# A change to a kernel

A Trainium2 kernel in raw Bass. Each change is traced through the code before it is run; then its result is given, and at the end why.

## The inputs

From the reference program:

~~~python
D_MODEL = 1024
BATCH = 1
SEQ = 256
DEPTH = 2
GRID_W = 64
CTX_LEN = 256
D_INNER = 2 * D_MODEL
SSD_WIDTH = D_INNER // 2
SSD_HEAD_DIM = 64
SSD_HEADS = SSD_WIDTH // SSD_HEAD_DIM
SSD_GROUPS = 2
SSD_STATE = 128
SSD_TAPS = 5
SSD_CHUNK = 128
CONF_WIDTH = D_INNER // 4
CONF_TAPS = 31
SC_WIDTH = D_INNER // 4
SC_TAPS = 3
D_FF = 2816
N_MOD = 9
MACARON_WEIGHT = 0.5
EPS = 1e-6
GN = SSD_GROUPS * SSD_STATE
XBC_WIDTH = SSD_WIDTH + 2 * GN
SSD_IN = XBC_WIDTH + 2 * SSD_HEADS
IN_WIDTH = SSD_IN + SSD_WIDTH + 2 * CONF_WIDTH + 3 * SC_WIDTH
kernel_name = "hybrid_ssd_conformer_shortconv_dit_block"
_drawn_inputs = setup_inputs
def setup_inputs(seed: int = 0) -> dict:
    key = jax.random.key(seed)
    ks = iter(jax.random.split(key, 32))
    nrm = lambda shape, s: jax.random.normal(next(ks), shape, jnp.float32) * s
    L = DEPTH
    dt0 = jnp.exp(jax.random.uniform(next(ks), (L, 2, SSD_HEADS), jnp.float32, np.log(1e-3), np.log(1e-1)))
    return {
        'x': nrm((BATCH, SEQ, D_MODEL), 1.0),
        'c': nrm((BATCH, D_MODEL), 1.0),
        'ctx': nrm((BATCH, CTX_LEN, D_MODEL), 1.0),
        'c_ctx': nrm((D_MODEL,), 1.0),
        'w_mod': nrm((L, D_MODEL, N_MOD * D_MODEL), D_MODEL ** -0.5),
        'b_mod': nrm((L, N_MOD * D_MODEL), 0.02),
        'norm_pre': 1.0 + nrm((L, 3, D_MODEL), 0.05),
        'norm_post': 1.0 + nrm((L, 3, D_MODEL), 0.05),
        'ffn_w_gate': nrm((L, 2, D_MODEL, D_FF), D_MODEL ** -0.5),
        'ffn_w_up': nrm((L, 2, D_MODEL, D_FF), D_MODEL ** -0.5),
        'ffn_w_down': nrm((L, 2, D_FF, D_MODEL), D_FF ** -0.5),
        'w_in': nrm((L, D_MODEL, IN_WIDTH), D_MODEL ** -0.5),
        'ssd_conv_w': nrm((L, SSD_TAPS, XBC_WIDTH), SSD_TAPS ** -0.5),
        'ssd_conv_b': nrm((L, XBC_WIDTH), 0.02),
        'ssd_dt_bias': dt0 + jnp.log(-jnp.expm1(-dt0)),
        'ssd_a_log': jnp.log(jax.random.uniform(next(ks), (L, 2, SSD_HEADS), jnp.float32, 1.0, 16.0)),
        'ssd_d': 1.0 + nrm((L, SSD_HEADS), 0.1),
        'ssd_norm': 1.0 + nrm((L, SSD_WIDTH), 0.05),
        'conf_conv_w': nrm((L, CONF_TAPS, CONF_WIDTH), CONF_TAPS ** -0.5),
        'conf_conv_b': nrm((L, CONF_WIDTH), 0.02),
        'conf_ln_g': 1.0 + nrm((L, CONF_WIDTH), 0.05),
        'conf_ln_b': nrm((L, CONF_WIDTH), 0.02),
        'sc_conv_w': nrm((L, SC_TAPS, SC_WIDTH), SC_TAPS ** -0.5),
        'sc_conv_b': nrm((L, SC_WIDTH), 0.02),
        'w_out': nrm((L, D_INNER, D_MODEL), D_INNER ** -0.5),
    }
def setup_inputs(seed=0):
    import zlib
    import numpy as np
    out = dict(_drawn_inputs(seed))
    spreads = {}
    factors = {'ssd_conv_b': 7.398,
     'ssd_d': 6.263,
     'ssd_norm': 3.129,
     'conf_conv_b': 8.0,
     'conf_ln_g': 5.852,
     'conf_ln_b': 35.163,
     'sc_conv_b': 7.854,
     'ctx': 4.19}
    for name, (base, spread) in spreads.items():
        noise = np.random.default_rng([zlib.crc32(name.encode()), seed]).standard_normal(out[name].shape)
        drawn = base * np.exp(spread * noise) if base else spread * noise
        out[name] = jnp.asarray(drawn.astype(out[name].dtype))
    for name, factor in factors.items():
        out[name] = (out[name] * factor).astype(out[name].dtype)
    return out
~~~

## The kernel

This version passes the check below. Parts that the changes do not touch are left out, as marked.

~~~python
from contextlib import ExitStack
import concourse.bass as bass
from concourse import mybir
F32 = mybir.dt.float32
F32R = mybir.dt.float32r
BF16 = mybir.dt.bfloat16
ALU = mybir.AluOpType
ACT = mybir.ActivationFunctionType
P = 128
CTX = 256
TOK = 512
TT = TOK // P
# ... lines 13 to 17 left out
class Signal:
    def __init__(self, sem):
        self.sem, self.base, self.count = sem, 0, 0
    def inc(self, n=1):
        self.count += n
        return self.sem
    def at(self, k):
        return k + self.base if not isinstance(k, int) or k > 0 else self.base
    def landed(self, k):
        return 16 * k + self.base
    def own(self, but=0):
        return self.count - but
class Kern:
# ... lines 31 to 33 left out
    def loop(self, eng, first, end):
        return CountedLoop(self, eng, first, end)
class CountedLoop:
    def __init__(self, K, eng, first, end):
        self.K, self.trips, self.fori = K, end - first, eng.Fori(first, end)
    def __enter__(self):
        self.before = [s.count for s in self.K.signals]
# ... lines 41 to 51 left out
def weight_hi(K, act, panel_k, slot, half, kn, nth):
    act.wait_ge(K.raw_full[slot].sem, K.raw_full[slot].landed(panel_k))
    act.wait_ge(K.half_done.sem, K.half_done.at(nth - 1))
    ins = K.nc.scalar.activation(K.wh[:, half, 0:kn, :], K.raw[:, slot, 0:kn, half * P:half * P + P],
                                              ACT.Copy)
    ins.then_inc(K.hi_done.inc(), 1)
def weight_lo(K, dve, slot, half, kn, nth):
    dve.wait_ge(K.hi_done.sem, K.hi_done.at(nth + 1))
    ins = K.nc.vector.tensor_tensor(K.wl[:, half, 0:kn, :], K.raw[:, slot, 0:kn, half * P:half * P + P],
                                                 r32(K.wh[:, half, 0:kn, :]), ALU.subtract)
    ins.then_inc(K.lo_done.inc(), 1)
def product_half(K, pe, bank, half, kn, xh, xl, tok, first, last, nth, ready=None):
    t0, tn = tok
    pe.wait_ge(K.lo_done.sem, K.lo_done.at(nth + 1))
    for k in range(kn):
# ... lines 67 to 69 left out
        K.nc.tensor.matmul(bank[:, 0:tn], K.wh[:, half, k, :], h, start=first and k == 0, stop=False)
        K.nc.tensor.matmul(bank[:, 0:tn], K.wh[:, half, k, :], l, start=False, stop=False)
        ins = K.nc.tensor.matmul(bank[:, 0:tn], K.wl[:, half, k, :], h, start=False, stop=last and k == kn - 1)
    ins.then_inc(K.half_done.inc(), 1)
def load_mod(K, sp, w_mod, q, panel):
    sp.wait_ge(K.mod_lo.sem, K.mod_lo.at(2 * panel))
    sp.dma_start(K.raw_mod[:, :, :], panel_src(w_mod, 0, 8, P * q)).then_inc(K.mod_full.inc(16), 16)
def mod_hi(K, act, h, parity, panel):
    act.wait_ge(K.mod_full.sem, K.mod_full.landed(panel + 1))
    act.wait_ge(K.mod_mm.sem, K.mod_mm.at(h))
    ins = K.nc.scalar.activation(K.mod_split[:, 0], K.raw_mod[:, :, parity * P:parity * P + P], ACT.Copy)
    ins.then_inc(K.mod_hi_done.inc(), 1)
def mod_lo(K, dve, h, parity):
    dve.wait_ge(K.mod_hi_done.sem, K.mod_hi_done.at(h + 1))
    ins = K.nc.vector.tensor_tensor(K.mod_split[:, 1], K.raw_mod[:, :, parity * P:parity * P + P],
                                                r32(K.mod_split[:, 0]), ALU.subtract)
    ins.then_inc(K.mod_lo.inc(), 1)
def mod_mm(K, pe, h, parity, panel, split):
    pe.wait_ge(K.mod_lo.sem, K.mod_lo.at(h + 1))
    pe.wait_ge(K.mod_row.sem, K.mod_row.at(panel))
    for k in range(8):
        cond = K.cond[:, 4 * k:4 * k + P]
# ... lines 92 to 108 stand in the diff
    bias = K.par[:, layer, 0, bass.ds(q, 2)].unsqueeze(2).to_broadcast([P, 2, 2])
    ins = K.nc.vector.tensor_tensor(K.mod[:, layer, bass.ds(q, 2), :],
                                                  K.bank[7][:, 0:4].rearrange("p (q s) -> p q s", s=2), bias, ALU.add)
    ins.then_inc(K.mod_evac.inc(), 1)
def stats_pe(K, pe, src, tok, j, n, nth):
    pe.wait_ge(K.sq_ready.sem, K.sq_ready.at(nth + 1))
    for t in range(tok[1] // P):
        ins = K.nc.tensor.matmul(K.bank[5][:, t:t + 1], src[:, t * P:t * P + P], K.ones[:, 0:1],
                                 start=j == 0 and t == 0, stop=j == n - 1, skip_group_check=True)
    ins.then_inc(K.stat_done.inc(), 1)
def rstd_dve(K, dve, tok, width, stats, nth):
    n = tok[1] // P
    dve.wait_ge(K.stat_done.sem, K.stat_done.at(stats))
    ins = K.nc.vector.tensor_scalar(K.ms[:, 0:n], K.bank[5][:, 0:n], 1.0 / width, EPS, ALU.mult, ALU.add)
    ins.then_inc(K.dve_step.inc(), 1)
    dve.wait_ge(K.dve_step.sem, K.dve_step.own())
    K.nc.vector.reciprocal(K.ms[:, 0:n], K.ms[:, 0:n]).then_inc(K.ms_ready.inc(), 1)
    dve.wait_ge(K.rstd_ready.sem, K.rstd_ready.at(nth))
    ins = K.nc.vector.tensor_tensor(
              K.diag[:, 0:n, :], K.ident[:, :].unsqueeze(1).to_broadcast([P, n, P]),
              K.rstd[:, 0:n].unsqueeze(2).to_broadcast([P, n, P]), ALU.mult)
# ... lines 130 to 137 left out
    ins = K.nc.tensor.matmul(K.bank[6][:, 0:n], K.ones[:, :],
                                           K.diag[:, 0:n // P, :].rearrange("p t n -> p (t n)"), start=True, stop=True)
# ... lines 140 to 145 left out
        ins = K.nc.scalar.activation(K.sq[:, j % 2, 0:tn], K.res[:, j, t0:t0 + tn], ACT.Square)
# ... lines 147 to 154 left out
def prenorm_act(K, act, layer, which, tok, un_buf, uh):
    t0, tn = tok
    weight_hi(K, act, 0, 0, 0, 8, 0)
    for j in range(8):
# ... lines 159 to 166 left out
        act.wait_ge(K.act_step.sem, K.act_step.own())
        K.nc.scalar.activation(uh[:, j, t0:t0 + tn], un[:, 0:tn], ACT.Copy).then_inc(K.uh_ready.inc(), 1)
        if j == 4:
            weight_hi(K, act, 0, 0, 1, 8, 1)
def prenorm_dve(K, dve, layer, which, tok, un_buf, uh, ul):
    t0, tn = tok
    nc = K.nc
    def normed(j):
        dve.wait_ge(K.ul_ready.sem, K.ul_ready.own())
        ins = nc.vector.tensor_tensor(un_buf[:, j % 2, 0:tn], K.res[:, j, t0:t0 + tn], K.bank[6][:, 0:tn], ALU.mult)
        ins.then_inc(K.un_ready.inc(), 1)
    scale = K.mod[:, layer, 8 * (3 * which + 1):8 * (3 * which + 2), :]
    nc.vector.tensor_scalar(K.gain[:, :, :], scale, 1.0, None, ALU.add).then_inc(K.dve_step.inc(), 1)
    dve.wait_ge(K.dve_step.sem, K.dve_step.own())
    g = K.par[:, layer, 0, 72 + 8 * which:80 + 8 * which].unsqueeze(2).to_broadcast([P, 8, 2])
    nc.vector.tensor_tensor(K.gain[:, :, :], K.gain[:, :, :], g, ALU.mult).then_inc(K.dve_step.inc(), 1)
    dve.wait_ge(K.dve_step.sem, K.dve_step.own())
# ... lines 184 to 189 left out
        ins = nc.vector.tensor_tensor(ul[:, j, t0:t0 + tn], un_buf[:, j % 2, 0:tn], r32(uh[:, j, t0:t0 + tn]), ALU.subtract)
# ... lines 191 to 193 left out
def post_gain_dve(K, dve, layer, which, weight):
# ... lines 195 to 197 left out
    dve.wait_ge(K.dve_step.sem, K.dve_step.own())
    g = K.par[:, layer, 0, 96 + 8 * which:104 + 8 * which].unsqueeze(2).to_broadcast([P, 8, 2])
    nc.vector.tensor_tensor(K.pgain[:, :, :], K.pgain[:, :, :], g, ALU.mult).then_inc(K.pgain_ready.inc(), 1)
def post_tile_act(K, act, bank, j, tok, y, stats):
# ... lines 202 to 205 left out
    for s in range(2):
        if s * CTX >= t0:
            a = s * CTX - t0
            ins = K.nc.scalar.activation(y[:, j, a:a + CTX], bank[:, a:a + CTX], ACT.Copy, scale=K.pgain[:, j, s:s + 1])
    ins.then_inc(K.y_ready.inc(), 1)
def residual_dve(K, dve, tok, y, stats, nth):
# ... lines 212 to 215 left out
    for j in range(9):
        if j < 8:
            K.nc.vector.tensor_tensor(y[:, j, 0:tn], y[:, j, 0:tn], K.bank[6][:, 0:tn], ALU.mult).then_inc(K.dve_step.inc(), 1)
        if j > 0:
            i = j - 1
            dve.wait_ge(K.dve_step.sem, K.dve_step.own(j < 8))
            ins = K.nc.vector.tensor_tensor(K.res[:, i, t0:t0 + tn], K.res[:, i, t0:t0 + tn], y[:, i, 0:tn], ALU.add)
            ins.then_inc(K.res_ready.inc(), 1)
class OutProduct:
    def __init__(self, K, w, parts, order, xh, xl, tok, xtok, y, halves, panels, stats, norms, norm_follows, mods=0,
                 mod_h=0, mod_layer=0, mod_q=0):
        self.K, self.w, self.parts, self.xh, self.xl, self.tok, self.xtok, self.y = K, w, parts, xh, xl, tok, xtok, y
        self.order = order
        self.halves, self.panels, self.stats, self.norms = halves, panels, stats, norms
        self.mods, self.mod_h, self.mod_layer, self.mod_q = mods, mod_h, mod_layer, mod_q
        self.norm_follows = norm_follows
        self.kstart = [sum(parts[:n]) for n in range(len(parts))]
        self.n_panels = len(order)
        self.first = [p == min(q for q in range(len(order)) if order[q][0] == order[p][0]) for p in range(len(order))]
        self.last = [p == max(q for q in range(len(order)) if order[q][0] == order[p][0]) for p in range(len(order))]
    def src(self, p):
        pair, part = self.order[p]
        return panel_src(self.w, self.kstart[part], self.parts[part], 2 * P * pair), self.parts[part]
    def sp(self, sp, following):
        K = self.K
        for p in range(self.n_panels):
            if p < self.mods // 2:
                load_mod(K, sp, K.w_mod[self.mod_layer], self.mod_q + 2 * p, self.mod_h // 2 + p)
            if p + 2 < self.n_panels:
                src, kn = self.src(p + 2)
            elif p + 2 - self.n_panels < len(following):
                src, kn = following[p + 2 - self.n_panels]
# ... lines 248 to 251 left out
    def pe(self, pe, bank_free, before, ready):
        K, n = self.K, 0
        for p, (pair, part) in enumerate(self.order):
            k0 = self.kstart[part]
            for half in range(2):
                j = 2 * pair + half
                if self.first[p] and pair >= 2:
                    pe.wait_ge(K.y_ready.sem, K.y_ready.at(j - 3))
                elif self.first[p]:
                    bank_free(pair)
                before(n)
                product_half(K, pe, K.bank[2 * (pair % 2) + half], half, self.parts[part], lambda k: self.xh(k0 + k),
                             lambda k: self.xl(k0 + k), self.xtok, self.first[p], self.last[p], self.halves + n,
                             ready.get(n))
                h = self.mod_h + n
                if n < self.mods:
                    mod_mm(K, pe, h, half, h // 2, K.mod_split)
                if half == 1 and 2 <= h and n <= self.mods:
                    mod_fold(K, pe, h // 2 - 1)
                if self.last[p] and pair >= 1:
                    stats_pe(K, pe, K.sq[:, half, :], self.tok, j - 2, 8, self.stats + j - 2)
                n += 1
        if self.mods:
            mod_fold(K, pe, (self.mod_h + self.mods) // 2 - 1)
        for j in (6, 7):
            stats_pe(K, pe, K.sq[:, j % 2, :], self.tok, j, 8, self.stats + j)
        rstd_pe(K, pe, self.tok, self.norms)
        if self.norm_follows:
            next_rms_pe(K, pe, self.tok, self.stats + 8, self.norms + 1)
    def act(self, act, skip=0):
        K = self.K
        for n in range(2 * self.n_panels + 2):
            p, half, h = n // 2, n % 2, self.mod_h + n
            if skip <= n < 2 * self.n_panels:
                weight_hi(K, act, self.panels + p // 2, p % 2, half, self.parts[self.order[p][1]], self.halves + n)
            if n == 0:
# ... lines 288 to 295 stand in the diff
                post_tile_act(K, act, K.bank[2 * (j // 2 % 2) + j % 2], j, self.tok, self.y, self.stats)
        rstd_act(K, act, self.tok, self.norms)
        if self.norm_follows:
            next_rms_act(K, act, self.tok, self.stats + 8, self.norms + 1)
    def dve(self, dve, skip=0):
        K = self.K
        for n in range(2 * self.n_panels + 1):
            p, half, h = n // 2, n % 2, self.mod_h + n
            if skip <= n < 2 * self.n_panels:
# ... lines 305 to 310 stand in the diff
            for back in (2, 1):
                self.mod_out(dve, (self.mod_h + self.mods) // 2 - back)
        residual_dve(K, dve, self.tok, self.y, self.stats + 8, self.norms)
        if self.norm_follows:
            next_rms_dve(K, dve, self.tok, self.stats + 8, self.norms + 1)
    def mod_out(self, dve, panel):
        mod_out(self.K, dve, self.mod_layer, self.mod_q + 2 * panel - self.mod_h, panel)
def feed_forward(K, layer, which, tok, mod_layer, mod_q, mods_loop, mods_down, following):
    nc = K.nc
    ff = which // 2
    w_gate, w_up, w_down = K.w_gate[layer, ff], K.w_up[layer, ff], K.w_down[layer, ff]
# ... lines 322 to 325 left out
    with ExitStack() as mem:
        tag = f"{layer}{which}"
        if mods_loop or mods_down:
# ... lines 329 to 338 left out
        out = OutProduct(K, w_down, (8, 8, FT - 16), [(pair, part) for pair in range(4) for part in range(3)], lambda k: hh[:, k, :], lambda k: hl[:, k, :], tok, (0, tn), y,
                         4 * pairs, pairs, 0, 1, bool(following), mods_down, 4 * pairs if mods_loop else 0, mod_layer,
                         mod_q + (4 * pairs if mods_loop else 0))
        block = mem.enter_context(nc.Block(no_gpsimd_drain=True))
        @block.sync
        def _(sp):
            def next_panels(i, gate, up):
                sp.wait_ge(K.lo_done.sem, K.lo_done.at(4 * i + 2))
                load_panel(K, sp, 0, *gate)
                if mods_loop:
# ... lines 349 to 351 left out
            if mods_loop:
                load_mod(K, sp, w_mod, mod_q, 0)
            with K.loop(sp, 0, pairs - 1) as i:
                next_panels(i, (panel_src(w_gate, 0, 8, 2 * P * i + 2 * P), 8), (panel_src(w_up, 0, 8, 2 * P * i + 2 * P), 8))
                if mods_loop:
# ... lines 357 to 360 left out
        def _(pe):
            def trip(i, first):
                for half in range(4):
                    if half % 2 == 0:
                        pe.wait_ge((K.silu_done, K.prod_done)[half // 2].sem, (K.silu_done, K.prod_done)[half // 2].at(2 * i))
                    product_half(K, pe, K.bank[half], half % 2, 8, lambda k: uh[:, k, :], lambda k: ul[:, k, :], tok,
                                 True, True, 4 * i + half, (K.ul_ready, 0) if first and half == 0 else None)
                    if mods_loop:
                        mod_mm(K, pe, 4 * i + half, half % 2, 2 * i + half // 2, K.mod_split)
                        if half % 2 and not (first and half == 1):
                            mod_fold(K, pe, 2 * i - 1 + half // 2)
# ... lines 372 to 379 left out
        def _(act):
            prenorm_act(K, act, layer, which, tok, sil, uh)
            def hidden_hi(f, at):
                act.wait_ge(K.prod_done.sem, K.prod_done.at(f + 1))
                ins = nc.scalar.activation(hh[:, bass.ds(f, 1), :].rearrange("p a n -> p (a n)"), hf[:, at, 0:tn], ACT.Copy)
                ins.then_inc(K.hh_done.inc(), 1)
            def silu(i, j):
                act.wait_ge(K.half_done.sem, K.half_done.at(4 * i + j + 1))
                act.wait_ge(K.prod_done.sem, K.prod_done.at(2 * i + j - 1))
                nc.scalar.activation(sil[:, j, 0:tn], K.bank[j][:, 0:tn], ACT.Silu).then_inc(K.silu_done.inc(), 1)
            def mod(i, n):
                if mods_loop:
                    mod_hi(K, act, 4 * i + n, n % 2, 2 * i + n // 2)
            def trip(i, first, last):
                if not first:
# ... lines 395 to 410 stand in the diff
                else:
                    weight_hi(K, act, pairs, 0, 0, out.parts[0], 4 * pairs)
                mod(i, 3)
                hidden_hi(2 * i, 0)
            trip(0, True, False)
            with K.loop(act, 1, pairs - 1) as i:
                trip(i, False, False)
            trip(pairs - 1, False, True)
            weight_hi(K, act, pairs, 0, 1, out.parts[0], 4 * pairs + 1)
            hidden_hi(FT - 1, 1)
            out.act(act, skip=2)
        @block.vector
        def _(dve):
            prenorm_dve(K, dve, layer, which, tok, sil, uh, ul)
            def product(i, j):
                dve.wait_ge(K.silu_done.sem, K.silu_done.at(2 * i + j + 1))
                dve.wait_ge(K.half_done.sem, K.half_done.at(4 * i + 2 + j + 1))
                ins = nc.vector.tensor_tensor(hf[:, j, 0:tn], sil[:, j, 0:tn], K.bank[2 + j][:, 0:tn], ALU.mult)
                ins.then_inc(K.prod_done.inc(), 1)
            def hidden_lo(f, at):
                dve.wait_ge(K.hh_done.sem, K.hh_done.at(f + 1))
                h = bass.ds(f, 1)
                ins = nc.vector.tensor_tensor(hl[:, h, :].rearrange("p a n -> p (a n)"), hf[:, at, 0:tn],
                                                           r32(hh[:, h, :]).rearrange("p a n -> p (a n)"), ALU.subtract)
                ins.then_inc(K.hl_done.inc(), 1)
# ... lines 436 to 441 stand in the diff
                if not first:
                    weight_lo(K, dve, 0, 1, 8, 4 * i + 1)
                mod(i, 0, first)
                if not first:
                    hidden_lo(2 * i - 1, 1)
                weight_lo(K, dve, 1, 0, 8, 4 * i + 2)
                mod(i, 1, first)
                weight_lo(K, dve, 1, 1, 8, 4 * i + 3)
                mod(i, 2, first)
                if not last:
                    weight_lo(K, dve, 0, 0, 8, 4 * i + 4)
                else:
                    weight_lo(K, dve, 0, 0, out.parts[0], 4 * pairs)
                mod(i, 3, first)
# ... lines 456 to 462 left out
            weight_lo(K, dve, 0, 1, out.parts[0], 4 * pairs + 1)
# ... lines 464 to 474 left out
HALVES = [(kind, 2 * pair + half) for kind, pair in
          (("gate", 0), ("value", 0), ("gate", 1), ("value", 1), ("z", 0), ("z", 1), ("z", 2), ("z", 3),
           ("sc_c", 0), ("sc_h", 0), ("sc_b", 0), ("sc_c", 1), ("sc_h", 1), ("sc_b", 1),
           ("xbc", 0), ("xbc", 1), ("xbc", 2), ("xbc", 3), ("xbc", 4), ("xbc", 5)) for half in range(2)]
# ... lines 479 to 481 left out
NH = len(HALVES)
# ... lines 483 to 491 left out
def project(K, M, layer, last, following):
# ... lines 493 to 496 left out
    with ExitStack() as mem:
        def sb(name, shape, dt=F32):
            return mem.enter_context(nc.sbuf_tensor(f"{name}_{layer}", shape, dt))
# ... lines 500 to 513 left out
        def _(sp):
            src = K.w_in[layer][:, DT0:DT0 + 32].rearrange("(k p) n -> p k n", p=P)
            sp.dma_start(wdt[:, :, :], src).then_inc(K.dtw_in.inc(16), 16)
            for p in range(NH // 2):
                panel = w_in_panel(K, layer, p + 2) if p + 2 < NH // 2 else following[p + 2 - NH // 2]
                sp.wait_ge(K.lo_done.sem, K.lo_done.at(2 * p + 2))
                load_panel(K, sp, p % 2, *panel)
# ... lines 521 to 553 left out
        def _(act):
            prenorm_act(K, act, layer, 1, FULL, acc, uh)
            act.wait_ge(K.pads_zero.sem, K.pads_zero.at(5))
            for n in range(NH + 2):
                if 2 <= n < NH:
                    weight_hi(K, act, n // 4, n // 2 % 2, n % 2, 8, n)
                if n == 2:
                    act.wait_ge(K.dtw_in.sem, K.dtw_in.at(16))
                    nc.scalar.activation(wdh[:, :, :], wdt[:, :, :], ACT.Copy).then_inc(K.dtw_hi.inc(), 1)
# ... lines 563 to 587 left out
                elif kind == "sc_c":
                    act.wait_ge(K.dve_read.sem, K.dve_read.at(reads(n - 6, "dve")))
                    ins = nc.scalar.activation(gate[:, tile % 2, 0:pn], bank[:, 0:pn], ACT.Copy)
# ... lines 591 to 594 left out
                elif kind == "xbc":
                    if tile >= 2:
                        act.wait_ge(K.xbc_conv.sem, K.xbc_conv.at(tile - 1))
                    ins = nc.scalar.activation(bpad[:, tile % 2, :, 2:2 + CTX],
                                                             bank[:, :].rearrange("p (s n) -> p s n", s=2), ACT.Copy)
# ... lines 600 to 608 left out
        def _(dve):
            def taps(tensors, weights, bias, steps, signal=None):
                for k in steps:
                    for i, (out, src) in enumerate(tensors):
                        if k == 0:
                            ins = nc.vector.tensor_scalar(out, src(k), weights(k), bias, ALU.mult, ALU.add)
                        else:
                            dve.wait_ge(K.dve_step.sem, K.dve_step.own(len(tensors) - 1 - (i if signal else 0)))
                            ins = nc.vector.scalar_tensor_tensor(out, src(k), weights(k), out, ALU.mult, ALU.add)
# ... lines 618 to 624 left out
            for n in range(NH + 2):
# ... lines 626 to 632 left out
                if n >= 2:
# ... lines 634 to 637 left out
                    if kind in ("value", "sc_h"):
                        dve.wait_ge(K.act_read.sem, K.act_read.at(reads(n - 4, "act")))
                        for s in seqs:
# ... lines 641 to 652 left out
                            if s == 0:
                                ins.then_inc(K.dve_step.inc(), 1)
                                dve.wait_ge(K.dve_step.sem, K.dve_step.own())
                        ins.then_inc(K.dve_read.inc(), 1)
                    elif kind == "sc_b":
                        j, buf = tile, tile % 2
                        dve.wait_ge(K.dve_read.sem, K.dve_read.own())
# ... lines 660 to 663 left out
                        dve.wait_ge(K.dve_step.sem, K.dve_step.own())
                        ins = nc.vector.tensor_tensor(M.ys[:, j, p0:p0 + pn], M.ys[:, j, p0:p0 + pn], bank[:, 0:pn], ALU.mult)
                        ins.then_inc(K.dve_read.inc(), 1)
                if n == 23:
                    dve.wait_ge(K.dt_raw.sem, K.dt_raw.at(1))
                    bias = K.dtb[:, layer, :].unsqueeze(1).to_broadcast([P, TT, 32])
                    ins = nc.vector.tensor_tensor(M.dt[:, :, :], K.bank[4][:, 0:P].rearrange("p (t h) -> p t h", t=TT), bias, ALU.add)
# ... lines 671 to 677 left out
                if n == LN_CENTRE:
                    dve.wait_ge(K.mean_ready.sem, K.mean_ready.at(1))
                    for t in range(GRP_T):
                        ins = nc.vector.scalar_tensor_tensor(conf[:, t, p0:p0 + pn], K.bank[7][:, 0:pn], -1.0 / (GRP_T * P),
                                                                             conf[:, t, p0:p0 + pn], ALU.mult, ALU.add)
# ... lines 683 to 690 left out
                if n >= 2 and HALVES[n - 2][0] == "xbc":
# ... lines 692 to 699 left out
                    dve.wait_ge(K.dve_step.sem, K.dve_step.own())
                    ins = nc.vector.scalar_tensor_tensor(view, bpad[:, t % 2, :, k:k + CTX], par[:, 2, 12 * k + t:12 * k + t + 1],
                                                                       view, ALU.mult, ALU.add)
                    ins.then_inc(K.xbc_conv.inc(), 1)
    K.end_phase()
HEADS, HD, GH = 16, 64, 8
CHUNKS = 2
class ScanPlan:
# ... lines 708 to 712 left out
    def prev(seq, c, d):
        first = c == 0 if d == 0 else c == 1
        if first:
            return None if seq == 0 else "init"
        return "mid"
def scan(K, M, layer, last):
    nc = K.nc
    plan = ScanPlan(last)
    with ExitStack() as mem:
        def sb(name, shape, dt=F32):
            return mem.enter_context(nc.sbuf_tensor(f"{name}_{layer}", shape, dt))
# ... lines 724 to 843 left out
        def _(act):
# ... lines 845 to 855 left out
            for seq in plan.seqs:
                for c in range(CHUNKS):
                    act.wait_ge(K.b_turned.sem, K.b_turned.at(turns + 1))
                    nc.scalar.activation(btm[:, c, :], K.bank[5][:, 0:2 * P], ACT.Copy).then_inc(K.b_ready.inc(), 1)
# ... lines 860 to 862 left out
                for c in range(CHUNKS):
# ... lines 864 to 866 left out
                    ins = nc.scalar.activation(cbt[:, :, :].rearrange("p g l -> p (g l)"), K.bank[5][:, 0:2 * P], ACT.Copy)
# ... lines 868 to 891 left out
        def _(dve):
# ... lines 893 to 897 left out
            V.tensor_scalar(flat(t_u[:]), flat(t_e[:]), 1.0, None, ALU.add).then_inc(K.dt_u.inc(), 1)
            dve.wait_ge(K.dt_u.sem, K.dt_u.own())
            V.tensor_scalar(flat(t_d[:]), flat(t_u[:]), -1.0, None, ALU.add).then_inc(K.dve_step.inc(), 1)
            dve.wait_ge(K.dve_step.sem, K.dve_step.own())
            V.tensor_scalar(flat(t_z[:]), flat(t_d[:]), 0.0, None, ALU.is_equal).then_inc(K.dve_step.inc(), 1)
            dve.wait_ge(K.dve_step.sem, K.dve_step.own())
            V.tensor_tensor(flat(t_d[:]), flat(t_d[:]), flat(t_z[:]), ALU.add).then_inc(K.dve_step.inc(), 1)
            dve.wait_ge(K.dve_step.sem, K.dve_step.own())
            V.reciprocal(flat(t_d[:]), flat(t_d[:])).then_inc(K.dve_step.inc(), 1)
            dve.wait_ge(K.dve_step.sem, K.dve_step.own())
            V.tensor_tensor(flat(t_d[:]), flat(t_d[:]), flat(t_e[:]), ALU.mult).then_inc(K.dve_step.inc(), 1)
            dve.wait_ge(K.dve_step.sem, K.dve_step.own())
            dve.wait_ge(K.dt_ln.sem, K.dt_ln.at(1))
            V.tensor_tensor(flat(t_ln[:]), flat(t_ln[:]), flat(t_d[:]), ALU.mult).then_inc(K.dve_step.inc(), 1)
            dve.wait_ge(K.dve_step.sem, K.dve_step.own())
            V.tensor_tensor(flat(t_z[:]), flat(t_z[:]), flat(t_e[:]), ALU.mult).then_inc(K.dve_step.inc(), 1)
            dve.wait_ge(K.dve_step.sem, K.dve_step.own())
            V.tensor_tensor(flat(t_ln[:]), flat(t_ln[:]), flat(t_z[:]), ALU.add).then_inc(K.dve_step.inc(), 1)
            dve.wait_ge(K.dve_step.sem, K.dve_step.own())
            ins = V.scalar_tensor_tensor(flat(dt[:]), raw, 0.0, flat(t_ln[:]), ALU.max, ALU.add)
            ins.then_inc(K.dve_step.inc(), 1)
            dve.wait_ge(K.dve_step.sem, K.dve_step.own())
# ... lines 920 to 925 left out
            dve.wait_ge(K.dve_step.sem, K.dve_step.own())
            V.tensor_copy(flat(tot[:]), K.bank[4][:, P:2 * P]).then_inc(K.dve_step.inc(), 1)
            dve.wait_ge(K.dve_step.sem, K.dve_step.own())
            V.tensor_scalar(flat(neg[:]), flat(cum[:]), -1.0, None, ALU.mult).then_inc(K.dve_step.inc(), 1)
            dve.wait_ge(K.dve_step.sem, K.dve_step.own())
            for d in range(2):
                ins = V.tensor_tensor(dec[:, :, d, :], tot[:, :, d, :], neg[:, d, :, :], ALU.add)
            ins.then_inc(K.cum_read.inc(), 1)
            turns = states = units = offs = gs = 0
            for seq in plan.seqs:
# ... lines 936 to 944 left out
                for c, d in plan.states[seq]:
                    prev = plan.prev(seq, c, d)
                    target = mid if (c == 0) == (d == 0) else init
                    if prev:
                        dve.wait_ge(K.decay_ready.sem, K.decay_ready.at(1))
                        dve.wait_ge(K.st_ready.sem, K.st_ready.own())
                        ins = V.tensor_tensor(target[:, d, :, :], state[prev][:, d, :, :], bh(etot[:, 2 * seq + c, d, :], HEADS), ALU.mult)
                        ins.then_inc(K.dve_step.inc(), 1)
                        dve.wait_ge(K.dve_step.sem, K.dve_step.own())
                    dve.wait_ge(K.state_mm.sem, K.state_mm.at(states + 1))
                    for g in range(2):
                        half = target[:, d, GH * g:GH * g + GH, :].rearrange("p h n -> p (h n)")
                        ins = V.tensor_tensor(half, half, K.bank[2 + g][:, :], ALU.add) if prev else V.tensor_copy(half, K.bank[2 + g][:, :])
# ... lines 958 to 961 left out
                for c in range(CHUNKS):
                    t = 2 * seq + c
                    def sums(g):
# ... lines 965 to 970 left out
                        for d in entering:
# ... lines 972 to 975 left out
                            dve.wait_ge(K.off_used.sem, K.off_used.own())
                            offs += 1
                            add = tmp[:, d, :, :].rearrange("p h n -> p (h n)")
                            within = K.bank[g][:, :] if d == entering[0] else y_flat
                            ins = V.tensor_tensor(y_flat, add, within, ALU.add)
                            if d == entering[-1]:
                                ins.then_inc(K.ytm_ready.inc(), 1)
                            else:
                                ins.then_inc(K.dve_step.inc(), 1)
                                dve.wait_ge(K.dve_step.sem, K.dve_step.own())
                    def gated(g):
                        dve.wait_ge(K.y_turned.sem, K.y_turned.at(gs + g + 1))
                        for i in range(4):
                            ins = V.scalar_tensor_tensor(gt[:, i, :], fm(4 * g + i, t), K.dskip[:, layer, 4 * g + i:4 * g + i + 1],
                                                         K.bank[4][:, i * P:i * P + P], ALU.mult, ALU.add)
                        ins.then_inc(K.g_ready.inc(), 1)
                        dve.wait_ge(K.g_ready.sem, K.g_ready.own())
# ... lines 993 to 1010 left out
def mix_out(K, M, layer, last, following):
# ... lines 1012 to 1014 left out
    with ExitStack() as mem:
        def sb(name, shape, dt=F32):
            return mem.enter_context(nc.sbuf_tensor(f"{name}_{layer}", shape, dt))
# ... lines 1018 to 1037 left out
        def _(act):
            weight_hi(K, act, 0, 0, 0, 8, 0)
            for i in range(8):
                nc.scalar.activation(xh[:, 8 + i, t0:t0 + tn], conv(i), ACT.Copy).then_inc(K.xh_ready.inc(), 1)
# ... lines 1042 to 1051 left out
            for j in range(8):
                act.wait_ge(K.yn_ready.sem, K.yn_ready.at(j + 1))
                ins = nc.scalar.activation(xh[:, j, t0:t0 + tn], M.z[:, j, t0:t0 + tn], ACT.Copy, scale=gain[:, j:j + 1])
# ... lines 1055 to 1092 left out
        def sb(name, shape, dt=F32):
            return mem.enter_context(nc.sbuf_tensor(f"{name}_{layer}", shape, dt))
# ... lines 1095 to 1104 left out
PACKS = 3
def param_rows(K, layer):
    I = K.inputs
    rows = lambda ap: ap.rearrange("(a p) -> a p", p=P)
    return [
        (0, 0, rows(I["b_mod"][layer])),
# ... lines 1111 to 1114 left out
        (2, 60, rows(I["ssd_conv_b"][layer])),
        (2, 72, rows(I["conf_conv_b"][layer])),
        (2, 76, rows(I["conf_ln_g"][layer])),
        (2, 80, rows(I["conf_ln_b"][layer])),
        (2, 84, I["sc_conv_w"][layer].rearrange("k (a p) -> (k a) p", p=P)),
        (2, 96, rows(I["sc_conv_b"][layer])),
        (2, 100, rows(I["ssd_norm"][layer])),
    ]
PACK_ROWS = (120, 124, 108)
def opening(K, following):
    nc, I = K.nc, K.inputs
    L = K.layers
    with ExitStack() as mem:
# ... lines 1128 to 1130 left out
        stage = mem.enter_context(nc.sbuf_tensor("stage", [P, 6, 8, 2 * P], F32))
        split = mem.enter_context(nc.sbuf_tensor("mod_split", [P, 4, 2, 8, P], F32R))
        block = mem.enter_context(nc.Block(no_gpsimd_drain=True))
        x_tiles = [I["ctx"][0, t * P:(t + 1) * P, :] for t in range(2)] + [I["x"][0, t * P:(t + 1) * P, :] for t in range(2)]
        def raw_mod(h):
            panel = K.raw[:, h // 2] if h < 4 else stage[:, h // 2 - 2]
            return panel[:, :, h % 2 * P:h % 2 * P + P]
        @block.sync
        def _(sp):
# ... lines 1140 to 1158 left out
            for slot, panel in enumerate(following):
                sp.wait_ge(K.mod_lo.sem, K.mod_lo.at(2 + 2 * slot))
                load_panel(K, sp, slot, *panel)
        @block.gpsimd
        def _(pool):
# ... lines 1164 to 1175 left out
            nc.gpsimd.memset(K.fold[:, :], 0.0).then_inc(K.const_step.inc(), 1)
# ... lines 1177 to 1180 left out
            select(K.fold[:, :], [[-1, 2]], 0, 1, ALU.not_equal, 1.0, n).then_inc(K.const_step.inc(), 1)
            select(K.fold[:, :], [[-1, 2]], -2, 1, ALU.not_equal, 1.0, n + 3).then_inc(K.const_step.inc(), 1)
# ... lines 1183 to 1186 left out
        def _(pe):
            def params(layer):
                for n in range(PACKS):
                    rows = PACK_ROWS[n]
# ... lines 1191 to 1195 left out
                    ins = nc.tensor.transpose(K.bank[1 + at % 2][:, 0:rows], pr[0:rows, at, :], K.ident[0:rows, 0:rows])
                    ins.then_inc(K.turn.inc(), 1)
            def mods(first):
                for h in range(first, first + 8):
                    mod_mm(K, pe, h, h % 2, h // 2, split[:, h % 4])
                    if h % 2 and h > 1:
                        mod_fold(K, pe, h // 2 - 1)
# ... lines 1203 to 1208 left out
            mods(0)
# ... lines 1210 to 1222 left out
            mods(8)
            mod_fold(K, pe, 7)
        @block.scalar
        def _(act):
            def params(layer):
                for n in range(PACKS):
                    rows, at = PACK_ROWS[n], layer * PACKS + n
                    act.wait_ge(K.turn.sem, K.turn.at(2 + at + (8 if layer else 0)))
                    ins = nc.scalar.activation(K.par[:, layer, n, 0:rows], K.bank[1 + at % 2][:, 0:rows], ACT.Copy)
                    ins.then_inc(K.turned.inc(), 1)
            def mods(first):
                for h in range(first, first + 8):
                    full = K.raw_full[h // 2] if h < 4 else K.stage_full[h // 2 - 2]
                    act.wait_ge(full.sem, full.landed(1))
# ... lines 1237 to 1244 stand in the diff
                act.dma_start(xt[:, t, :], x_tiles[t]).then_inc(K.x_in.inc(16), 16)
            act.wait_ge(K.turn.sem, K.turn.at(1))
            act.wait_ge(K.const_step.sem, K.const_step.at(17))
            ins = nc.scalar.activation(K.condf[:, :, :], K.bank[0][:, 0:16].rearrange("p (s k) -> p k s", k=8), ACT.Silu)
            ins.then_inc(K.act_step.inc(), 1)
            act.wait_ge(K.act_step.sem, K.act_step.own())
            cond = K.cond[:, 0:32].rearrange("p (k c) -> p k c", c=4)
            nc.scalar.activation(cond[:, :, 0:2], K.condf[:, :, :], ACT.Copy).then_inc(K.turned.inc(), 1)
            params(0)
            mods(0)
            for j in range(8):
                act.wait_ge(K.turn.sem, K.turn.at(2 + PACKS + j))
                nc.scalar.activation(K.res[:, j, :], K.bank[j % 4][:, :], ACT.Copy).then_inc(K.res_ready.inc(), 1)
            next_rms_act(K, act, FULL, 0, 1)
# ... lines 1259 to 1265 stand in the diff
            cond = K.cond[:, 0:32].rearrange("p (k c) -> p k c", c=4)
            ins = nc.vector.tensor_tensor(cond[:, :, 2:4], K.condf[:, :, :], r32(cond[:, :, 0:2]), ALU.subtract)
            ins.then_inc(K.cond_ready.inc(), 1)
            dve.wait_ge(K.turned.sem, K.turned.at(1 + PACKS))
            for h in range(16):
                if h == 8:
                    next_rms_dve(K, dve, FULL, 0, 1)
# ... lines 1273 to 1280 stand in the diff
            for half in range(2):
                h = slice(64 * half, 64 * half + 64)
                d = K.dload[h, :, :].rearrange("p l (j two) -> p l two j", two=2)[:, :, half, :]
                nc.vector.tensor_copy(K.dskip[h, :, :], d).then_inc(K.small_seen.inc(), 1)
    K.end_phase()
def closing(K):
    nc = K.nc
    with ExitStack() as mem:
        ot = mem.enter_context(nc.sbuf_tensor("ot", [P, 2, 8 * P], F32))
        block = mem.enter_context(nc.Block(no_gpsimd_drain=True))
# ... lines 1291 to 1300 left out
        def _(act):
            for n in range(4):
                act.wait_ge(K.turn.sem, K.turn.at(n + 1))
                ins = nc.scalar.activation(ot[:, n // 2, n % 2 * 512:n % 2 * 512 + 512], K.bank[n][:, :], ACT.Copy)
# ... lines 1305 to 1312 left out
def hybrid_block(nc, inputs, out, stop=None):
    K = Kern()
    K.nc, K.inputs, K.out = nc, inputs, out
    K.stop = stop
    K.layers = inputs["w_mod"].shape[0]
    K.d_ff = inputs["ffn_w_gate"].shape[3]
    K.w_mod, K.w_gate, K.w_up, K.w_down = (inputs[n] for n in ("w_mod", "ffn_w_gate", "ffn_w_up", "ffn_w_down"))
    K.w_in, K.w_out = inputs["w_in"], inputs["w_out"]
    assert inputs["w_mod"].shape[1] == 8 * P and K.d_ff % (2 * P) == 0 and 16 * P < K.d_ff <= 24 * P
    L = K.layers
    with ExitStack() as ctx:
        def sb(name, shape, dt=F32):
            return ctx.enter_context(nc.sbuf_tensor(name, shape, dt))
        K.signals = []
        def signal(name):
            K.signals.append(Signal(ctx.enter_context(nc.semaphore(name))))
            return K.signals[-1]
        K.a_exp = signal("a_exp")
        K.act_read = signal("act_read")
        K.act_step = signal("act_step")
        K.b_ready = signal("b_ready")
        K.b_turned = signal("b_turned")
        K.cb_mm = signal("cb_mm")
        K.cb_ready = signal("cb_ready")
        K.cent_ready = signal("cent_ready")
        K.cond_in = signal("cond_in")
        K.cond_ready = signal("cond_ready")
        K.const_step = signal("const_step")
        K.conv_done = signal("conv_done")
        K.cum_read = signal("cum_read")
        K.cum_ready = signal("cum_ready")
        K.decay_ready = signal("decay_ready")
        K.diag_ready = signal("diag_ready")
        K.diff_ready = signal("diff_ready")
        K.dt_abs = signal("dt_abs")
        K.dt_exp = signal("dt_exp")
        K.dt_ln = signal("dt_ln")
        K.dt_out = signal("dt_out")
        K.dt_raw = signal("dt_raw")
        K.dt_ready = signal("dt_ready")
        K.dt_u = signal("dt_u")
        K.dtw_hi = signal("dtw_hi")
        K.dtw_in = signal("dtw_in")
        K.dtw_ready = signal("dtw_ready")
        K.dve_read = signal("dve_read")
        K.dve_step = signal("dve_step")
        K.e_ready = signal("e_ready")
        K.g_ready = signal("g_ready")
        K.half_done = signal("half_done")
        K.hh_done = signal("hh_done")
        K.hi_done = signal("hi_done")
        K.hl_done = signal("hl_done")
        K.ln_ready = signal("ln_ready")
        K.lo_done = signal("lo_done")
        K.m_ready = signal("m_ready")
        K.mean_ready = signal("mean_ready")
        K.mod_evac = signal("mod_evac")
        K.mod_fold = signal("mod_fold")
        K.mod_hi_done = signal("mod_hi_done")
        K.mod_lo = signal("mod_lo")
        K.mod_mm = signal("mod_mm")
        K.mod_row = signal("mod_row")
        K.ms_ready = signal("ms_ready")
        K.off_mm = signal("off_mm")
        K.off_used = signal("off_used")
        K.pads_zero = signal("pads_zero")
        K.params_in = signal("params_in")
        K.params_late = signal("params_late")
        K.pgain_ready = signal("pgain_ready")
        K.prod_done = signal("prod_done")
        K.rb_ready = signal("rb_ready")
        K.res_ready = signal("res_ready")
        K.rstd_ready = signal("rstd_ready")
        K.silu_done = signal("silu_done")
        K.small_in = signal("small_in")
        K.small_seen = signal("small_seen")
        K.sq_ready = signal("sq_ready")
        K.st_ready = signal("st_ready")
        K.stat_done = signal("stat_done")
        K.state_mm = signal("state_mm")
        K.stored = signal("stored")
        K.turn = signal("turn")
        K.turned = signal("turned")
        K.uh_ready = signal("uh_ready")
        K.ul_ready = signal("ul_ready")
        K.un_ready = signal("un_ready")
        K.x_in = signal("x_in")
        K.xbc_conv = signal("xbc_conv")
        K.xbc_out = signal("xbc_out")
        K.xd_ready = signal("xd_ready")
        K.xs_turned = signal("xs_turned")
        K.xw_ready = signal("xw_ready")
        K.y_mm = signal("y_mm")
        K.y_ready = signal("y_ready")
        K.y_turned = signal("y_turned")
        K.xh_ready = signal("xh_ready")
        K.xl_ready = signal("xl_ready")
        K.yn_ready = signal("yn_ready")
        K.ytm_ready = signal("ytm_ready")
        K.raw_full = [signal(f"raw_full{n}") for n in range(2)]
        K.mod_full = signal("mod_full")
        K.stage_full = [signal(f"stage_full{n}") for n in range(6)]
        K.bank = [ctx.enter_context(nc.psum_tensor(f"bank{n}", [P, 512], F32)) for n in range(8)]
        K.res = sb("res", [P, 8, TOK])
        K.raw = sb("raw", [P, 2, 8, 2 * P])
        K.split = sb("split", [P, 2, 2, 8, P], F32R)
        K.wh, K.wl = K.split[:, 0], K.split[:, 1]
        K.sq = sb("sq", [P, 2, TOK])
        K.diag = K.sq[:, 0, :].rearrange("p (t n) -> p t n", n=P)
        K.par = sb("par", [P, L, PACKS, P])
# ... lines 1423 to 1429 stand in the diff
        K.ident, K.ones = sb("ident", [P, P]), sb("ones", [P, P])
        K.identb = sb("identb", [P, P], BF16)
        K.tri = sb("tri", [P, 2, P])
        K.mask = sb("mask", [P, 2, P], BF16)
        K.dskip = sb("dskip", [P, L, 8])
        K.dload = sb("dload", [P, L, 16])
        K.dtb, K.alog = sb("dtb", [P, L, 32]), sb("alog", [P, L, 32])
        def ff_first(layer, ff):
            return [(panel_src(w[layer, ff], 0, 8, 0), 8) for w in (K.w_gate, K.w_up)]
        opening(K, ff_first(0, 0))
        for layer in range(L):
# ... lines 1441 to 1470 left out
~~~

## The check

Each version is built for the chip and then run in the instruction-level simulator with its race detector on. The run must end, and the outputs must be finite and agree with the reference within bounds. A version can fail by a data race, a semaphore race, a deadlock, NaN or inf, wrong values, a read of memory that it has not written, or a refusal by the build. The simulator fills memory that was never written with NaN and refuses most reads of bytes that still belong to an earlier tile. The race detector takes semaphore waits and drains, with what follows from them, as order. Queue order serves between TensorE's matmuls and transposes, except in the row-tile case below; on another engine it does not order a compute instruction's write after an earlier compute instruction's read, whatever the distance. It also counts as data races, when nothing orders them, two engines on one PSUM bank and 32-partition quadrant, reads included; two matmuls from different row tiles of one tiling mode into one bank and quadrant; and two Pool instructions in which different Q7 cores both read or both write the same 16 partitions, the cores being counted from each operand's start partition. A wait on an engine's compute instruction covers its earlier compute instructions. Most reads of SBUF or PSUM bytes last written under another tensor's name are refused, padding included.

## Change 1, to the kernel above

~~~diff
--- before.py
+++ after.py
@@ -92,17 +92,20 @@
         out = K.bank[4][:, parity * 2 * P:(parity + 1) * 2 * P].rearrange("p (w n) -> p w n", w=2)
         ins = K.nc.tensor.matmul(out, cond, split[:, :, k, :], start=k == 0, stop=k == 7)
     ins.then_inc(K.mod_mm.inc(), 1)
-def mod_row(K, act, panel):
-    act.wait_ge(K.mod_mm.sem, K.mod_mm.at(2 * panel + 2))
-    act.wait_ge(K.mod_fold.sem, K.mod_fold.at(panel))
-    K.nc.scalar.activation(K.rows[:, :], K.bank[4][0:4, :], ACT.Copy).then_inc(K.mod_row.inc(), 1)
+def mod_row(K, dve, panel):
+    dve.wait_ge(K.mod_mm.sem, K.mod_mm.at(2 * panel + 2))
+    dve.wait_ge(K.mod_fold.sem, K.mod_fold.at(panel))
+    parts = K.bank[4][0:4, :].rearrange("p (t w n) -> p w t n", w=2, n=P)
+    rows = K.rows[:, :].rearrange("p (t n) -> p t n", n=P)
+    K.nc.vector.tensor_copy(rows, parts[:, 0]).then_inc(K.dve_step.inc(), 1)
+    dve.wait_ge(K.dve_step.sem, K.dve_step.own())
+    K.nc.vector.tensor_tensor(rows, rows, parts[:, 1], ALU.add).then_inc(K.mod_row.inc(), 1)
 def mod_fold(K, pe, panel):
     pe.wait_ge(K.mod_row.sem, K.mod_row.at(panel + 1))
     pe.wait_ge(K.mod_evac.sem, K.mod_evac.at(panel))
     for t in range(2):
-        for w in range(2):
-            ins = K.nc.tensor.matmul(K.bank[7][:, 2 * t:2 * t + 2], K.rows[:, (2 * t + w) * P:(2 * t + w + 1) * P],
-                                     K.fold[:, :], start=w == 0, stop=w == 1)
+        ins = K.nc.tensor.matmul(K.bank[7][:, 2 * t:2 * t + 2], K.rows[:, t * P:t * P + P], K.fold[:, :],
+                                 start=True, stop=True)
     ins.then_inc(K.mod_fold.inc(), 1)
 def mod_out(K, dve, layer, q, panel):
     dve.wait_ge(K.mod_fold.sem, K.mod_fold.at(panel + 1))
@@ -288,8 +291,6 @@
                 act.wait_ge(K.pgain_ready.sem, K.pgain_ready.at(1))
             if 1 <= n <= self.mods:
                 mod_hi(K, act, h - 1, 1 - half, (h - 1) // 2)
-            if half == 1 and h - 1 >= 2 and n <= self.mods + 1 and self.mods:
-                mod_row(K, act, (h - 1) // 2 - 1)
             if n >= 2 and self.last[p - 1]:
                 j = 2 * self.order[p - 1][0] + half
                 act.wait_ge(K.half_done.sem, K.half_done.at(self.halves + n - 1))
@@ -305,6 +306,9 @@
                 weight_lo(K, dve, p % 2, half, self.parts[self.order[p][1]], self.halves + n)
             if 1 <= n <= self.mods:
                 mod_lo(K, dve, h - 1, 1 - half)
+            if half == 1 and h - 1 >= 2 and n <= self.mods + 1 and self.mods:
+                mod_row(K, dve, (h - 1) // 2 - 1)
+            if 1 <= n <= self.mods:
                 if half == 1 and (h - 1) // 2 >= 2:
                     self.mod_out(dve, (h - 1) // 2 - 2)
         if self.mods:
@@ -395,16 +399,12 @@
                     weight_hi(K, act, i, 0, 1, 8, 4 * i + 1)
                 mod(i, 0)
                 if not first:
-                    if mods_loop:
-                        mod_row(K, act, 2 * i - 1)
                     hidden_hi(2 * i - 1, 1)
                 weight_hi(K, act, i, 1, 0, 8, 4 * i + 2)
                 mod(i, 1)
                 silu(i, 0)
                 weight_hi(K, act, i, 1, 1, 8, 4 * i + 3)
                 mod(i, 2)
-                if mods_loop:
-                    mod_row(K, act, 2 * i)
                 silu(i, 1)
                 if not last:
                     weight_hi(K, act, i + 1, 0, 0, 8, 4 * i + 4)
@@ -436,6 +436,8 @@
             def mod(i, n, first):
                 if mods_loop:
                     mod_lo(K, dve, 4 * i + n, n % 2)
+                    if n == 2 or n == 0 and not first:
+                        mod_row(K, dve, 2 * i - 1 + n // 2)
                     if n % 2 == 0 and not first:
                         mod_out(K, dve, mod_layer, mod_q + 2 * (2 * i - 2 + n // 2), 2 * i - 2 + n // 2)
             def trip(i, first, last):
@@ -1237,8 +1239,6 @@
                     act.wait_ge(K.mod_mm.sem, K.mod_mm.at(h - 3))
                     ins = nc.scalar.activation(split[:, h % 4, 0], raw_mod(h), ACT.Copy)
                     ins.then_inc(K.mod_hi_done.inc(), 1)
-                    if h % 2 == 0 and h:
-                        mod_row(K, act, h // 2 - 1)
             for pack, row, src in param_rows(K, 0)[0::2]:
                 act.dma_start(pr[row:row + src.shape[0], pack, :], src).then_inc(K.params_in.inc(16), 16)
             for t in range(TT):
@@ -1259,7 +1259,6 @@
             for layer in range(1, L):
                 params(layer)
             mods(8)
-            mod_row(K, act, 7)
         @block.vector
         def _(dve):
             dve.wait_ge(K.turned.sem, K.turned.at(1))
@@ -1273,8 +1272,11 @@
                 dve.wait_ge(K.mod_hi_done.sem, K.mod_hi_done.at(h + 1))
                 ins = nc.vector.tensor_tensor(split[:, h % 4, 1], raw_mod(h), r32(split[:, h % 4, 0]), ALU.subtract)
                 ins.then_inc(K.mod_lo.inc(), 1)
+                if h % 2 == 0 and h >= 2:
+                    mod_row(K, dve, h // 2 - 1)
                 if h % 2 == 0 and h >= 4:
                     mod_out(K, dve, 0, h - 4, h // 2 - 2)
+            mod_row(K, dve, 7)
             for panel in (6, 7):
                 mod_out(K, dve, 0, 2 * panel, panel)
             dve.wait_ge(K.small_in.sem, K.small_in.at(16 * 3 * L))
@@ -1423,7 +1425,7 @@
         K.mod = sb("mod", [P, L, 72, 2])
         K.condf = sb("condf", [P, 8, 2])
         K.cond = sb("cond", [P, 28 + P], F32R)
-        K.rows = sb("rows", [4, 4 * P])
+        K.rows = sb("rows", [4, 2 * P])
         K.fold = sb("fold", [4, 2])
         K.gain, K.pgain = sb("gain", [P, 8, 2]), sb("pgain", [P, 8, 2])
         K.ms, K.rstd = sb("ms", [P, TT]), sb("rstd", [P, TT])
~~~

### Trace

1. The diff, in order.
- `mod_row`: moves from ACT to DVE. It reads `K.bank[4][0:4, :]`, writes `K.rows`, increments `dve_step` and then `mod_row`, and waits on `mod_mm`, `mod_fold` and `dve_step`.
- `mod_fold`: one matmul per t instead of two, from `K.rows[:, t*P:t*P+P]` into `K.bank[7]`.
- `OutProduct.act` and `.dve`: the call moves and sits between `mod_lo` and `mod_out`.
- Feed-forward ACT trip: two calls are removed.
- Feed-forward DVE `mod(i, n, first)`: a call at n == 2, and at n == 0 when not first.
- Opening ACT: the calls at even h and for panel 7 are removed. Opening DVE gains both.
- `K.rows`: [4, 512] becomes [4, 256].

2. Does the arithmetic survive? `mod_mm` writes bank 4 at `parity * 2 * P` as `(w n)`, so column = 256t + 128w + n. The view `"p (t w n) -> p w t n"` gives `parts[:, 0]` = columns 0..127 and 256..383, and `parts[:, 1]` = 128..255 and 384..511. Both are [4, 2, 128], the shape of `rows`. The old fold summed w through two accumulating matmuls; the new one sums w on DVE in fp32 and folds once. The column slices 0..127 and 128..255 fit [4, 256]. Values agree apart from rounding.

3. Are the operands legal? `tensor_copy` reads PSUM and writes fp32 SBUF. `tensor_tensor(rows, rows, parts[:, 1], ALU.add)` has one SBUF and one PSUM input. The Trainium skill's PSUM page permits at most one PSUM tensor input on VectorE. The start partition is 0 for every operand. In the fold matmuls, `start=True` clears bits of bank 7, not data, and no open accumulation remains there: t=1 leaves t=0's finished columns intact.

4. Cross-engine order on bank 4 and `rows`. `mod_mm` for panel p waits `K.mod_row.at(panel)`, and the increment sits on the second DVE instruction, so it covers the copy. `mod_row` waits `mod_mm.at(2p+2)` before touching bank 4, and `mod_fold.at(p)` before overwriting rows that fold p-1 read. For p=0, 1 and 7 in the opening that is mod_mm 2, 4, 16 and fold 0, 1, 7. PE and DVE stay apart.

5. Can the opening block? At h=2 DVE does row 0, needing mod_mm 2; ACT's split for h=2 needs none of the rows. At h=8 `next_rms_dve` runs before row 3. PE's `mods(0)` ends at h=7 with `mod_fold(2)`, needing row 2, made at DVE h=6. Then PE reaches the statistics, and `mods(8)` needs `mod_row.at(4)`, met after row 3 at DVE h=8. Row 7 comes after the loop, before `mod_out(7)`. No cycle appears.

6. Can the feed-forward trips block? Trip i=3: `mod(3,0)` does row 5, needing mod_mm 12 and fold 5. PE issues mod_mm 11 and then fold 4 in trip 2, giving counts 12 and 5. `mod(3,2)` does row 6, needing mod_mm 14 and fold 6; fold 5 comes after mod_mm 13 at half 1. That fold needs evacuation 4, and `mod_out(4)` runs in `mod(3,0)` straight after row 5. In trip 0 only row 0 is made. This closes.

7. Does `OutProduct` make every row? The move requires n = mods+1 to occur in `range(2 * self.n_panels + 1)`, n up to 24 for 12 panels. The printed lines leave out how `mods_down` is set. A value of 22 or less is covered; no finding is drawn from 24.

8. Now the new same-engine dependency. DVE issues
`K.nc.vector.tensor_copy(rows, parts[:, 0]).then_inc(K.dve_step.inc(), 1)`,
`dve.wait_ge(K.dve_step.sem, K.dve_step.own())`,
then the add that reads and rewrites `rows`. The Trainium skill's VectorE page says the DRAIN does not make a same-engine read-after-write safe; a semaphore does. So the wait must hold each time it executes. What threshold is it given?

9. `own` returns `self.count - but`, a Python number. `at` adds a `k` that may contain the loop variable; `own` takes none. In unrolled code, such as the opening's 16 values of h or `OutProduct.dve`, `count` advances with every traced increment, so each wait has a fresh threshold. Trip 0 of the feed-forward is also unrolled, so row 0 is ordered.

10. The middle trips go through a counted loop. ACT prints `with K.loop(act, 1, pairs - 1) as i: trip(i, False, False)`; the DVE counterpart is in left-out lines, but its `trip(i, first, last)` uses symbolic thresholds such as `at(4 * i + ...)` in the same form. `d_ff` 2816 gives 22 hidden tiles and 11 pairs, hence 9 loop trips, i = 1..9. `CountedLoop.__enter__` stores `[s.count for s in self.K.signals]` and uses `eng.Fori(first, end)`: one traced body, run nine times.

11. Let `dve_step` be C on entering the loop. Tracing the body calls `inc()` twice, once in each `mod_row`, so the two waits become C+1 and C+2.
- i=1: the copy for row 1 brings C+1, wait C+1: ordered. The copy for row 2 brings C+2, wait C+2: ordered.
- i=2: the semaphore already stands at C+2. The copy for row 3 is issued and the wait for C+1 passes at once, before the copy completes. The wait for C+2 after row 4's copy passes too.
- i=9: the semaphore is at C+16 before the first copy, and both waits are empty.

12. Could the left-out part of `CountedLoop` repair this? The saved counts suit scaling the totals on exit, once the increments per trip are known. Inside the body `own()` is evaluated while that number is still being gathered, and the other printed loop waits all use `at(...)` or `landed(...)` with i. Those lines are unseen, so some doubt stays, but the printed `own` has no per-trip term.

13. Does another wait lie between copy and add? None: the only wait there is the `dve_step` one. The waits on `mod_mm` and `mod_fold` precede the copy. From i=2 on, the add reads and overwrites `rows` with nothing ordering it after the copy's write.

14. Are the other removals safe? ACT drops `mod_row` and with it waits on `mod_mm` and `mod_fold`; `mod_hi` keeps its own `mod_mm.at(h)` wait before rewriting `K.mod_split`. Bank 4 loses its ACT reader in these phases, which leaves no ACT and DVE pair there.

15. Weighing. Arithmetic, legality and cross-engine order hold, and no cycle is shown. The first fault expected is in a feed-forward phase with `mods_loop`, second loop trip: `tensor_copy` into `K.rows` and the following `tensor_tensor`, guarded by a stale `own()` threshold. It holds on every schedule, since the threshold was met in the first loop trip. The forecast is a data race on `K.rows`.

Verdict before the run: it fails with a data race (chance of passing: 12 in 100).

### Result

The version failed with a data race.

~~~text
RaceCondition: Single-core race (core 0)
READ(rows) without proper synchronization with prior op WRITE(rows) which is DVE instruction #99, but this READ is only synchronized with DVE instructions through #94.
Prior Instruction I-2369 : DVE TensorCopy wait:S[mod_fold]>=R[DVE_tmp_2366] out=[dt.float32@rows_set:[[256, 4], [1, 256]]] in=[dt.float32@bank4_set:[[512, 4], [256, 2], [1, 128]]]  update:S[dve_step]++1
Current Instruction I-2371 : DVE TensorTensor wait:S[dve_step]>=13 out=[dt.float32@rows_set:[[256, 4], [1, 256]]] in=[dt.float32@rows_set:[[256, 4], [1, 256]], dt.float32@bank4_set+128:[[512, 4], [256, 2], [1, 128]]] op=AluOpType.add  update:S[mod_row]++1
~~~

## Why change 1 failed

Another version passed the same check. Against the failing version:

~~~diff
--- before.py
+++ after.py
@@ -97,8 +97,8 @@
     dve.wait_ge(K.mod_fold.sem, K.mod_fold.at(panel))
     parts = K.bank[4][0:4, :].rearrange("p (t w n) -> p w t n", w=2, n=P)
     rows = K.rows[:, :].rearrange("p (t n) -> p t n", n=P)
-    K.nc.vector.tensor_copy(rows, parts[:, 0]).then_inc(K.dve_step.inc(), 1)
-    dve.wait_ge(K.dve_step.sem, K.dve_step.own())
+    K.nc.vector.tensor_copy(rows, parts[:, 0]).then_inc(K.mod_row_hi.inc(), 1)
+    dve.wait_ge(K.mod_row_hi.sem, K.mod_row_hi.at(panel + 1))
     K.nc.vector.tensor_tensor(rows, rows, parts[:, 1], ALU.add).then_inc(K.mod_row.inc(), 1)
 def mod_fold(K, pe, panel):
     pe.wait_ge(K.mod_row.sem, K.mod_row.at(panel + 1))
@@ -300,7 +300,7 @@
             next_rms_act(K, act, self.tok, self.stats + 8, self.norms + 1)
     def dve(self, dve, skip=0):
         K = self.K
-        for n in range(2 * self.n_panels + 1):
+        for n in range(2 * self.n_panels + 2):
             p, half, h = n // 2, n % 2, self.mod_h + n
             if skip <= n < 2 * self.n_panels:
                 weight_lo(K, dve, p % 2, half, self.parts[self.order[p][1]], self.halves + n)
@@ -1374,6 +1374,7 @@
         K.mod_lo = signal("mod_lo")
         K.mod_mm = signal("mod_mm")
         K.mod_row = signal("mod_row")
+        K.mod_row_hi = signal("mod_row_hi")
         K.ms_ready = signal("ms_ready")
         K.off_mm = signal("off_mm")
         K.off_used = signal("off_used")
~~~

The cause is the wait between the two DVE instructions of `mod_row`: `dve.wait_ge(K.dve_step.sem, K.dve_step.own())`. `own` returns `self.count - but`, a build-time number with no term for the trip. In the feed-forward's counted loop the body is traced once, so every trip repeats the same threshold. The semaphore keeps rising by two a trip, once per `mod_row`. After the first loop trip both thresholds are already met.

The message shows this. I-2369, the copy into `rows`, has a register threshold on `mod_fold`, which places it in a loop. I-2371 waits for the constant `dve_step>=13`. The copy is DVE instruction #99, and the add is ordered only through #94.

The repair gives the copy its own signal, `K.mod_row_hi`, raised once per panel and awaited with `at(panel + 1)`, which carries the loop variable. Each add now waits for its own copy, so this is a cure.

The deciding rule comes from the Trainium skill's VectorE page: the DRAIN does not make a same-engine read-after-write safe, and a semaphore does. That page measured stale tail columns on trn2 for an op reading a tile that the previous op had just written. A chip is therefore exposed to stale `rows` as well; this kernel was not run on one.

The trace in hindsight. Steps 9 to 11 decided it: `own` has no per-trip term, the body is traced once, and `dve_step` gains two a trip. The recount holds: 22 hidden tiles, 11 pairs, loop trips i = 1 to 9, C+16 before the last trip's first copy. 

Step 10 took the DVE loop from the ACT one, and step 12 left open whether the unseen part of `CountedLoop` adjusts the threshold. The printed `>=13` and the race settle both. The message does not name the trip that raced; by step 11 the second loop trip in step 15 is the first with a stale wait.

Step 7's doubt about a `mods_down` of 24 rests on left-out lines. The passing version also widens the range in `OutProduct.dve` from `2 * self.n_panels + 1` to `2 * self.n_panels + 2`, so that n reaches 25, which a `mods_down` of 24 would need for its last row. Whether that value occurs rests on left-out lines; the wider range has no part in the reported race.

To carry over. When a change adds a dependent pair of DVE instructions to a helper that is also called inside a counted loop, and the semaphore between them keeps rising, check that the wait between them has a threshold that moves with the trip; a build-time count then orders only the first trip.
